# A change to a kernel

A Trainium2 kernel in Tile. Each change is traced through the code before it is run; then its result is given, and at the end why.

## The inputs

From the reference program:

~~~python
D_MODEL = 1024
BATCH = 1
SEQ = 2048
DEPTH = 1
GRID_W = 64
CTX_LEN = 256
ATTN_WIDTH = 512
N_HEADS = 8
N_KV_HEADS = 2
HEAD_DIM = ATTN_WIDTH // N_HEADS
KV_REP = N_HEADS // N_KV_HEADS
KV_WIDTH = N_KV_HEADS * HEAD_DIM
CONV_WIDTH = D_MODEL - ATTN_WIDTH
CONV_HEADS = 8
CONV_K = 3
MIX_WIDTH = ATTN_WIDTH + CONV_WIDTH
IN_COLS = ATTN_WIDTH + 2 * KV_WIDTH + 3 * CONV_WIDTH
ROPE_THETA = 10000.0
ROPE_AXIS_DIM = HEAD_DIM // 2
ROPE_FREQS = ROPE_AXIS_DIM // 2
Q_BLOCK = 128
N_GROUPS = 4
EXPERTS_PER_GROUP = 8
N_EXPERTS = N_GROUPS * EXPERTS_PER_GROUP
TOP_K = 2
D_EXPERT = 768
MOE_BLOCK = 128
N_MOD = 6
EPS = 1e-6
kernel_name = "hybrid_gqa_shortconv_hmoe_dit_block"
_drawn_inputs = setup_inputs
def setup_inputs(seed: int = 0) -> dict:
    key = jax.random.key(seed)
    ks = jax.random.split(key, 21)
    f32 = jnp.float32
    L, D = DEPTH, D_MODEL
    def nrm(k, shape, scale):
        return jax.random.normal(k, shape, f32) * scale
    return {
        "x": nrm(ks[0], (BATCH, SEQ, D), 1.0),
        "c": nrm(ks[1], (BATCH, D), 1.0),
        "ctx": nrm(ks[2], (BATCH, CTX_LEN, D), 1.0),
        "c_ctx": nrm(ks[3], (D,), 1.0),
        "w_mod": nrm(ks[4], (L, D, N_MOD * D), 0.5 * D ** -0.5),
        "b_mod": nrm(ks[5], (L, N_MOD * D), 0.02),
        "norm1_g": 1.0 + nrm(ks[6], (L, D), 0.02),
        "w_in": nrm(ks[7], (L, D, IN_COLS), D ** -0.5),
        "q_norm_g": 1.0 + nrm(ks[8], (L, HEAD_DIM), 0.02),
        "k_norm_g": 1.0 + nrm(ks[9], (L, HEAD_DIM), 0.02),
        "conv_w": nrm(ks[10], (L, CONV_K, CONV_WIDTH), CONV_K ** -0.5),
        "attn_out_g": 1.0 + nrm(ks[11], (L, ATTN_WIDTH), 0.02),
        "conv_out_g": 1.0 + nrm(ks[12], (L, CONV_WIDTH), 0.02),
        "w_out": nrm(ks[13], (L, MIX_WIDTH, D), MIX_WIDTH ** -0.5),
        "norm2_g": 1.0 + nrm(ks[14], (L, D), 0.02),
        "w_group": nrm(ks[15], (L, D, N_GROUPS), D ** -0.5),
        "w_router": nrm(ks[16], (L, D, N_EXPERTS), D ** -0.5),
        "w_gate": nrm(ks[17], (L, N_EXPERTS, D, D_EXPERT), D ** -0.5),
        "w_up": nrm(ks[18], (L, N_EXPERTS, D, D_EXPERT), D ** -0.5),
        "w_down": nrm(ks[19], (L, N_EXPERTS, D_EXPERT, D), D_EXPERT ** -0.5),
        "final_g": 1.0 + nrm(ks[20], (D,), 0.02),
    }
def setup_inputs(seed=0):
    import zlib
    import numpy as np
    out = dict(_drawn_inputs(seed))
    spreads = {}
    factors = {'ctx': 4.595,
     'norm1_g': 5.696,
     'q_norm_g': 8.0,
     'k_norm_g': 8.0,
     'attn_out_g': 8.0,
     'conv_out_g': 8.0,
     'norm2_g': 4.683,
     'final_g': 2.944}
    for name, (base, spread) in spreads.items():
        noise = np.random.default_rng([zlib.crc32(name.encode()), seed]).standard_normal(out[name].shape)
        drawn = base * np.exp(spread * noise) if base else spread * noise
        out[name] = __import__('jax').numpy.asarray(drawn.astype(out[name].dtype))
    for name, factor in factors.items():
        out[name] = (out[name] * factor).astype(out[name].dtype)
    return out
~~~

## The kernel

This version passes the check below. Parts that the changes do not touch are left out, as marked.

~~~python
from contextlib import ExitStack
import numpy as np
import concourse.bass as bass
import concourse.tile as tile
from concourse import mybir
from concourse._compat import with_exitstack
F32 = mybir.dt.float32
F32R = mybir.dt.float32r
F16 = mybir.dt.float16
BF = mybir.dt.bfloat16
I32 = mybir.dt.int32
AF = mybir.ActivationFunctionType
OP = mybir.AluOpType
AX = mybir.AxisListType
ET = mybir.EngineType
P = 128
D = 1024
S = 2048
CTX = 256
KT = D // P
NT = S // P
KEYS = CTX + S
HEADS = 8
KVH = 2
HD = 64
CONV = 512
NE = 32
NG = 4
DE = 768
FT = DE // P
EPS = 1e-6
# ... lines 32 to 39 stand in the diff
def tile_block(ctx: ExitStack, tc: tile.TileContext, x, c, ctxt, c_ctx, w_mod, b_mod, norm1_g, w_in,
               q_norm_g, k_norm_g, conv_w, attn_out_g, conv_out_g, w_out, norm2_g, w_group, w_router,
               w_gate, w_up, w_down, final_g, rope_c, rope_s, out, caps=CAPS, stop=None, dump=None):
    nc = tc.nc
    V, A, T, G = nc.vector, nc.scalar, nc.tensor, nc.gpsimd
    def bc(src, off, n, parts=P):
        return bass.AP(tensor=src.tensor, offset=src.offset + off, ap=[[0, parts], [1, n]])
    per = ctx.enter_context(tc.tile_pool(name="per", bufs=1))
# ... lines 48 to 53 stand in the diff
    h2d = dram.tile([ROWS, D], F32, name="h2d")
    lists = dram.tile([NE * S, 2], I32, name="lists")
    jp = per.tile([P, P], F32, name="jp")
    G.iota(jp, pattern=[[1, P]], base=0, channel_multiplier=-1, allow_small_or_imprecise_dtypes=True)
    ident = per.tile([P, P], F32, name="ident")
    V.tensor_scalar(ident, jp, 0.0, None, op0=OP.is_equal)
    upper = per.tile([P, P], BF, name="upper")
    V.tensor_scalar(upper, jp, 0.0, None, op0=OP.is_gt)
# ... lines 62 to 65 left out
    blk = per.tile([P, P], F32, name="blk")
# ... lines 67 to 70 left out
    G.iota(iota32, pattern=[[1, NE]], base=0, channel_multiplier=0, allow_small_or_imprecise_dtypes=True)
    tokid = per.tile([P, NT], I32, name="tokid")
    G.iota(tokid, pattern=[[P, NT]], base=0, channel_multiplier=1)
    mhalf = per.tile([P, 16], F32, name="mhalf")
    V.memset(mhalf, -0.5)
    e64 = per.tile([P, 1], F32, name="e64")
    V.memset(e64, HD * EPS)
    AB = per.tile([P, 2, 2, KT], F32, name="AB")
    cols = per.tile([P, 48], F32, name="cols")
# ... lines 80 to 82 left out
        V.tensor_scalar(var, ss, scale, EPS, op0=OP.mult, op1=OP.add)
# ... lines 84 to 86 left out
    with ExitStack() as st:
        p0 = st.enter_context(tc.tile_pool(name="m0", bufs=1))
        wm = st.enter_context(tc.tile_pool(name="wm", bufs=3))
        ps = st.enter_context(tc.tile_pool(name="mps", bufs=1, space=bass.MemoryType.PSUM))
# ... lines 91 to 123 left out
    def load_split(stage, wh, wl, src, k, n):
        s_ = stage.tile([P, n], F32, name="wst")
        nc.sync.dma_start(s_, src)
        A.copy(wh[:, k, :], s_)
        V.tensor_sub(wl[:, k, :], s_, wh[:, k, :].bitcast(F32))
# ... lines 129 to 131 left out
    kvp = kv.enter_context(tc.tile_pool(name="kv", bufs=1))
    k1T = kvp.tile([P, KVH, KEYS], F32R, name="k1T")
# ... lines 134 to 137 left out
    with ExitStack() as st:
        wp = st.enter_context(tc.tile_pool(name="qw", bufs=1))
        stg = st.enter_context(tc.tile_pool(name="qstg", bufs=2))
        xp = st.enter_context(tc.tile_pool(name="qx", bufs=3))
        sp = st.enter_context(tc.tile_pool(name="qs", bufs=2))
        hp = st.enter_context(tc.tile_pool(name="qh", bufs=2))
        qp = st.enter_context(tc.tile_pool(name="qq", bufs=2))
        pp = st.enter_context(tc.tile_pool(name="qps", bufs=1, space=bass.MemoryType.PSUM))
        NQ = 768
        wh = wp.tile([P, KT, NQ], F32R, name="wh")
        wl = wp.tile([P, KT, NQ], F32R, name="wl")
# ... lines 149 to 177 left out
                hf = sp.tile([P, CH], F32, name="hf")
# ... lines 179 to 204 left out
            pq = pp.tile([P, 512], F32, name="pq", bufs=2) if lat else None
# ... lines 206 to 212 left out
        def head_norm(pq, pk, tt, lat):
# ... lines 214 to 233 left out
                zr = qp.tile([P, 10, HD], F32, name="zr")
# ... lines 235 to 243 left out
            if lat:
                qs = qp.tile([P, 8, 2, HD], F32R, name="qs")
# ... lines 246 to 248 left out
        def stacks(ks, qs, tt, lat):
            kt = tt + 2 if lat else tt
            tp = pp.tile([P, 2, 2, P], F32, name="tq", bufs=2)
# ... lines 252 to 256 left out
            if lat:
                qt = qp.tile([P, 8, P], F32, name="qt", bufs=1)
                for hb in range(2):
                    tq = pp.tile([P, 4, P], F32, name="tq", bufs=2)
# ... lines 261 to 264 left out
        xs = norm_load(-1)
# ... lines 266 to 268 left out
        xs = norm_load(0)
        pend = None
        for ch in range(-1, NCH):
            hh, hl = hcur
            lat = ch >= 0
            for j in range(CH // P):
                tt = max(ch, 0) * 2 + j
                z = project(hh, hl, j, lat)
                nw = head_norm(*z, tt, lat)
                if j == 0 and ch + 1 < NCH:
                    hcur = norm_T(xs, ch + 1)
                    if ch + 2 < NCH:
                        xs = norm_load(ch + 2)
                if pend is not None:
                    stacks(*pend)
                pend = (*nw, tt, lat)
        stacks(*pend)
        vm = qp.tile([P, 1], F32, name="vm")
        V.tensor_reduce(vm, vmx, axis=AX.X, op=OP.max)
# ... lines 288 to 293 left out
        V.tensor_scalar(vm2.bitcast(I32), vm2.bitcast(I32), 0x7F800000, None, op0=OP.bitwise_and)
# ... lines 295 to 298 left out
        V.tensor_scalar(eps_l, pb, 1024.0, None, op0=OP.mult)
# ... lines 300 to 311 left out
    with ExitStack() as st:
        qp = st.enter_context(tc.tile_pool(name="aq", bufs=3))
        ep = st.enter_context(tc.tile_pool(name="ae", bufs=3))
        sm = st.enter_context(tc.tile_pool(name="asm", bufs=2))
        op_ = st.enter_context(tc.tile_pool(name="ao", bufs=1))
        mp = st.enter_context(tc.tile_pool(name="amod", bufs=1))
        wp = st.enter_context(tc.tile_pool(name="cw", bufs=1))
        hp = st.enter_context(tc.tile_pool(name="ch", bufs=2))
        cp = st.enter_context(tc.tile_pool(name="cc", bufs=1))
# ... lines 321 to 327 stand in the diff
            cq, h = u
            q1[u] = qp.tile([P, QC], F32R, name="q1")
            q2[u] = qp.tile([HD + 1, QC], F32R, name="q2")
            qs = slice(cq * QC, (cq + 1) * QC)
            nc.sync.dma_start(q1[u].bitcast(F32), qTd[:, h, qs])
            nc.sync.dma_start(q2[u][0:HD].bitcast(F32), qTd[0:HD, h, qs])
        def max_piece(u, j, i):
            h = u[1]
# ... lines 336 to 343 stand in the diff
            V.tensor_reduce(m, rowmax[u], axis=AX.X, op=OP.max, negate=True)
            tq = pp.tile([P, 512], F32, name="ms")
            T.transpose(tq[0:4, 0:P], m, ident)
            mr = sm.tile([4, P], F32R, name="mr")
            V.tensor_scalar(mr, tq[0:4, 0:P], LIFT, None, op0=OP.add)
            nc.sync.dma_start(q2[u][HD:HD + 1, :].rearrange("a (j s) -> a j s", j=4).bitcast(F32), mr.bitcast(F32))
        pring, oraw = {}, {}
        def scores(u, d):
            g = u[1] // 4
            pf = ep.tile([P, 2, QC], F32, name="pf", bufs=2)
            ph = ep.tile([P, 2, QC], F16, name="ph")
            pl = ep.tile([P, 2, QC], F16, name="pl")
            for i in range(2):
                k = 2 * d + i
                ks = slice(k * P, (k + 1) * P)
                p_ = pp.tile([P, QC], F32, name="st", bufs=2)
# ... lines 360 to 365 left out
        def values(u, d):
# ... lines 367 to 370 left out
            po = oraw[u]
# ... lines 372 to 385 left out
        def finish_q(cq, j):
# ... lines 387 to 396 left out
            V.scalar_tensor_tensor(var, ss, 1.0 / HD, l2, op0=OP.mult, op1=OP.add)
            r = sm.tile([P, HEADS], F32, name="orr")
            G.tensor_tensor(r, var, mhalf[:, :HEADS], op=OP.pow)
# ... lines 400 to 402 left out
        def finish_t(cq, j, on):
            qt = cq * 4 + j
            tq = pp.tile([P, 512], F32, name="ms")
            oT = op_.tile([P, 4, P], F32, name="oT", bufs=2)
            for k in range(4):
                T.transpose(tq[:, k * P:(k + 1) * P], on[:, 2 * k:2 * k + 2].rearrange("p h d -> p (h d)"), ident)
# ... lines 409 to 416 stand in the diff
            for half in range(2):
                wh = wp.tile([P, KT, 6 * P], F32R, name="cwh")
                wl = wp.tile([P, KT, 6 * P], F32R, name="cwl")
                for k in range(KT):
                    s_ = cp.tile([P, 3, 2 * P], F32, name="cst")
                    nc.sync.dma_start(s_, w_in[0, k * P:(k + 1) * P, 768:2304].rearrange(
                        "p (j t) -> p j t", j=3)[:, :, half * 256:half * 256 + 256])
                    sv = s_.rearrange("p j t -> p (j t)")
                    A.copy(wh[:, k, :], sv)
                    V.tensor_sub(wl[:, k, :], sv, wh[:, k, :].bitcast(F32))
                    if half and k % 2:
                        yield
                def load_h(ch):
                    hh = hp.tile([P, KT, CH], F32R, name="hh")
                    hl = hp.tile([P, KT, CH], F32R, name="hl")
                    nc.sync.dma_start(hh.rearrange("p k t -> p (k t)").bitcast(F32), hs[ch, 0])
# ... lines 433 to 455 stand in the diff
                for ch in range(NCH):
                    hh, hl = nxt
                    if ch + 1 < NCH:
                        nxt = load_h(ch + 1)
                    cur = []
                    for c2 in range(2):
                        ct = half * 2 + c2
                        vb = cp.tile([P, CH + 2], F32, name=f"vb{c2}", bufs=2)
                        gb = cp.tile([P, CH + 1], F32, name=f"gb{c2}", bufs=2)
                        if prev is None:
# ... lines 466 to 494 left out
                for c2 in range(2):
# ... lines 496 to 498 left out
                    ct = half * 2 + c2
                    y, y2 = finish(ct, ve, prev[c2][1][:, CH:CH + 1], 1, S - 1, 0)
                    norm(ct, y, y2, 1, S - 1, 0)
        def mod2():
            for i in range(8):
# ... lines 504 to 513 left out
                pb = pp.tile([P, 512], F32, name="ms")
                T.matmul(pb[0:1, :], ones_f[:, 0:1], a, start=True, stop=True)
                br = mp.tile([1, 512], F32, name="br")
                nc.sync.dma_start(br, b_mod[0:1, cs])
                V.tensor_add(br, br, pb[0:1, :])
                nc.sync.dma_start(modrow[0:1, i * 512:(i + 1) * 512], br)
        mg, cg = mod2(), conv_gen()
        NU = len(units)
        for u in units[:2]:
            load_q(u)
# ... lines 524 to 530 stand in the diff
        for n, u in enumerate(units):
            if n + 2 < NU:
                load_q(units[n + 2])
            nx = units[n + 1] if n + 1 < NU else None
# ... lines 535 to 546 stand in the diff
                        finish_unit(units[n - 1])
                        if units[n - 1][1] == HEADS - 1:
                            tail += [(units[n - 1][0], j) for j in range(4)]
                else:
                    values(u, d - 1)
# ... lines 552 to 557 stand in the diff
        finish_unit(units[-1])
        for j in range(4):
            finish_t(units[-1][0], j, finish_q(units[-1][0], j))
        for _ in cg:
            pass
        for _ in mg:
            pass
    kv.close()
    if stop == "conv":
        nc.sync.dma_start(dump, mixT[4:8].rearrange("a p s -> (a p) s"))
        return
# ... lines 569 to 588 stand in the diff
        mp = st.enter_context(tc.tile_pool(name="om", bufs=2))
# ... lines 590 to 644 stand in the diff
            for b in range(2):
                tq = pp.tile([P, 4, P], F32, name="tq", bufs=2)
                for k in range(4):
                    T.transpose(tq[:, k, :], h2[:, (b * 4 + k) * P:(b * 4 + k + 1) * P], ident)
                A.copy(hT[:, b * 4:b * 4 + 4], tq)
            pl = pp.tile([P, NG + NE], F32, name="pl")
            for k in range(KT):
                T.matmul(pl, hT[:, k, :], wr[:, k, :], start=(k == 0), stop=(k == KT - 1))
            L = sp.tile([P, NG + NE], F32, name="L")
            V.tensor_copy(L, pl)
            def softmax(src, n, tag):
# ... lines 656 to 662 left out
                p_ = sp.tile([P, n], F32, name=tag + "p")
# ... lines 664 to 678 left out
            gw, goh = first_max(gp, NG, "gm")
# ... lines 680 to 711 left out
            slot = sp.tile([P, NE], F32, name="slot")
            V.tensor_add(slot, pr, base_e)
            for i in range(2):
                jk = sp.tile([P, NE], F32, name=f"jk{i}")
                df = sp.tile([P, 1], F32, name=f"df{i}")
                V.scalar_tensor_tensor(jk, slot, 1.0, OH[i], op0=OP.mult, op1=OP.mult, accum_out=df)
                di = sp.tile([P, 1], I32, name=f"di{i}")
                V.tensor_copy(di, df)
                w_ = G.indirect_dma_start(out=lists[:, :], out_offset=bass.IndirectOffsetOnAxis(ap=di[:, :1], axis=0),
                                          in_=ent[i], in_offset=None)
                for o in lw[1:]:
# ... lines 723 to 738 stand in the diff
        T.matmul(pc[0:NE, 0:1], ohacc, ones_f[:, 0:1], start=True, stop=True)
        T.matmul(pc[:, 64:64 + NE], ones_f, ohacc, start=True, stop=True)
        G.iota(cn[:, 0:1], pattern=[[0, 1]], base=0, channel_multiplier=1, allow_small_or_imprecise_dtypes=True)
        V.tensor_copy(cn[:, 1:2], pc[0:NE, 0:1])
        keyc = rt.tile([NE, 1], F32, name="keyc")
        V.scalar_tensor_tensor(keyc, cn[:, 1:2], float(NE), cn[:, 0:1], op0=OP.mult, op1=OP.subtract)
        keyr = rt.tile([NE, NE], F32, name="keyr")
        V.scalar_tensor_tensor(keyr, pc[0:NE, 64:64 + NE], float(NE), iota32[0:NE, :], op0=OP.mult, op1=OP.subtract)
        gtm = rt.tile([NE, NE], F32, name="gtm")
        rank = rt.tile([NE, 1], F32, name="rank")
        V.tensor_scalar(gtm, keyr, keyc, None, op0=OP.is_gt)
        V.tensor_reduce(rank, gtm, axis=AX.X, op=OP.add)
# ... lines 751 to 757 left out
        V.scalar_tensor_tensor(jk, R, 1.0, capr, op0=OP.mult, op1=OP.mult, accum_out=capc)
        ovf = rt.tile([NE, 1], F32, name="ovf")
        V.tensor_sub(ovf, cn[:, 1:2], capc)
        V.tensor_scalar(ovf, ovf, 0.0, 127.0, op0=OP.max, op1=OP.add)
        nbi = rt.tile([NE, 1], I32, name="nbi")
        V.tensor_copy(nbi, ovf)
        V.tensor_scalar(nbi, nbi, 7, None, op0=OP.arith_shift_right)
# ... lines 765 to 768 left out
        pd = pp.tile([P, 512], F32, name="tq", bufs=2)
# ... lines 770 to 774 left out
        G.iota(iob, pattern=[[1, MAXBLK]], base=0, channel_multiplier=0, allow_small_or_imprecise_dtypes=True)
# ... lines 776 to 781 left out
        off2 = rt.tile([NE, MAXBLK], F32, name="off2")
        V.scalar_tensor_tensor(off2, off, capc, b2, op0=OP.add, op1=OP.mult)
        pe = pp.tile([P, 512], F32, name="tq", bufs=2)
        T.matmul(pe[0:1, 0:NE], cn[:, 0:1], R, start=True, stop=True)
        T.matmul(pe[0:1, 32:32 + MAXBLK], cn[:, 0:1], b2, start=True, stop=True)
        T.matmul(pe[0:1, 96:96 + MAXBLK], ones_f[0:NE, 0:1], off2, start=True, stop=True)
        T.matmul(pe[0:1, 160:161], ones_f[0:NE, 0:1], nb, start=True, stop=True)
        tab = rt.tile([1, 161], I32, name="tab")
        V.tensor_copy(tab, pe[0:1, 0:161])
    if stop == "route":
        nc.sync.dma_start(dump[0:S, :], acc[0:S, :])
# ... lines 793 to 805 stand in the diff
                n = min(P, C - o)
                t = ip.tile([P, 2], I32, name=f"il{i}")
                row = e * S + o if start is None else e * S + start + o
# ... lines 809 to 897 stand in the diff
        sp = st.enter_context(tc.tile_pool(name="fs", bufs=4))
        fg = wp.tile([P, D], F32, name="fg")
        nc.scalar.dma_start(fg, bc(final_g, 0, D))
        o2 = out.rearrange("b s d -> (b s) d")
        for tt in range(NT):
            xt = xp.tile([P, D], F32, name="xt")
            nc.sync.dma_start(xt, acc[tt * P:(tt + 1) * P, :])
            ss = sp.tile([P, 1], F32, name="ss")
            o = xp.tile([P, D], F32, name="o")
            A.activation(o, xt, AF.Square, accum_out=ss)
            r = rstd_of(sp, ss, 1, 1.0 / D, "nf")
# ... lines 909 to 921 left out
def kernel(**inputs):
# ... lines 923 to 926 left out
    for name in _INS:
        a = np.ascontiguousarray(inputs[name])
        arrays[f"in_{name}_dram"] = a
        args.append(nc.dram_tensor(f"in_{name}_dram", a.shape, mybir.dt.from_np(a.dtype), kind="ExternalInput").ap())
    for name, a in zip(("rope_c", "rope_s"), _rope_tables()):
        arrays[f"in_{name}_dram"] = a
        args.append(nc.dram_tensor(f"in_{name}_dram", a.shape, F32, kind="ExternalInput").ap())
    args.append(nc.dram_tensor("out_0_dram", (1, S, D), F32, kind="ExternalOutput").ap())
# ... lines 935 to 938 left out
~~~

## The check

Each version is built for the chip and then run in the instruction-level simulator with its race detector on. The run must end, and the outputs must be finite and agree with the reference within bounds. A version can fail by a data race, a semaphore race, a deadlock, NaN or inf, wrong values, a read of memory that it has not written, or a refusal by the build. The simulator fills memory that was never written with NaN and refuses most reads of bytes that still belong to an earlier tile. Tile gives a tile its slot at its first write; tiles of one tag take their slots in the order in which the code first writes them, while other ready work may be reordered; a deadlock over slots is found when the kernel is built. The race detector takes semaphore waits and drains, with what follows from them, as order. Queue order serves between TensorE's matmuls and transposes, except in the row-tile case below; on another engine it does not order a compute instruction's write after an earlier compute instruction's read, whatever the distance. It also counts as data races, when nothing orders them, two engines on one PSUM bank and 32-partition quadrant, reads included; two matmuls from different row tiles of one tiling mode into one bank and quadrant; and two Pool instructions in which different Q7 cores both read or both write the same 16 partitions, the cores being counted from each operand's start partition. A wait on an engine's compute instruction covers its earlier compute instructions. Most reads of SBUF or PSUM bytes last written under another tensor's name are refused, padding included.

## Change 1, to the kernel above

~~~diff
--- before.py
+++ after.py
@@ -32,8 +32,10 @@
 CH = 256
 NCH = S // CH
 LIFT = 8.0
-CAPS = [208, 192, 184, 176, 176, 168, 168, 160, 160, 160, 152, 152, 152, 152, 144, 144,
-        144, 144, 136, 136, 136, 136, 128, 128, 128, 128, 128, 128, 128, 128, 128, 128]
+CAPS = [208, 200, 176, 172, 168, 164, 160, 156, 152, 152, 148, 144, 140, 140, 136, 136, 132, 132] + [128] * 14
+PLAN = [r for i in range(14) for r in (i, 18 + i)] + [14, 15, 16, 17]
+WS, XS = 4096.0, 2.0 ** -8
+RS = WS * XS
 ROWS = S + P
 MAXBLK = 64
 @with_exitstack
@@ -48,6 +50,8 @@
     dram = ctx.enter_context(tc.tile_pool(name="dram", bufs=1, space=bass.MemoryType.DRAM))
     hs = dram.tile([NCH, 2, P, KT * CH], F32, name="hs")
     qTd = dram.tile([P, HEADS, S], F32, name="qTd")
+    cvss = dram.tile([CONV // HD, S], F32, name="cvss")
+    cvrs = dram.tile([CONV // HD, S], F32, name="cvrs")
     modrow = dram.tile([1, 4 * D], F32, name="modrow")
     mixT = dram.tile([KT, P, S], F32, name="mixT")
     acc = dram.tile([ROWS, D], F32, name="acc")
@@ -321,7 +325,7 @@
         pp = st.enter_context(tc.tile_pool(name="aps", bufs=1, space=bass.MemoryType.PSUM))
         QC = 512
         NKT = KEYS // P
-        PIECES = [(0, 512), (512, 512), (1024, 512), (1536, 512), (2048, 256)]
+        PIECES = [(0, 1024), (1024, 1024), (2048, 256)]
         units = [(cq, h) for cq in range(S // QC) for h in range(HEADS)]
         q1, q2, rowmax = {}, {}, {}
         def load_q(u):
@@ -336,8 +340,10 @@
             o, n = PIECES[i]
             if j == 0 and i == 0:
                 rowmax[u] = sm.tile([P, 4, len(PIECES)], F32, name="mx")
-            p_ = pp.tile([P, 512], F32, name="mxp", bufs=2)
-            T.matmul(p_[:, :n], q1[u][:, j * P:(j + 1) * P], k1T[:, h // 4, o:o + n], start=True, stop=True)
+            p_ = pp.tile([P, 1024], F32, name="mxp")
+            for b in range(0, n, 512):
+                w = min(512, n - b)
+                T.matmul(p_[:, b:b + w], q1[u][:, j * P:(j + 1) * P], k1T[:, h // 4, o + b:o + b + w], start=True, stop=True)
             V.tensor_reduce(rowmax[u][:, j, i:i + 1], p_[:, :n], axis=AX.X, op=OP.max)
         def max_done(u):
             m = sm.tile([P, 4], F32, name="m")
@@ -409,8 +415,6 @@
             for k in range(4):
                 A.activation(oT[:, k, :], tq[:, k * P:(k + 1) * P], AF.Copy, scale=cols[:, 24 + k:25 + k])
             nc.sync.dma_start(mixT[0:4, :, qt * P:(qt + 1) * P].rearrange("k p s -> p k s"), oT)
-        g8 = wp.tile([P, 4], F32, name="g8")
-        V.tensor_scalar(g8, cols[:, 28:32], 8.0, None, op0=OP.mult)
         NPC = 8
         def conv_gen():
             cnt = 0
@@ -433,23 +437,21 @@
                     nc.sync.dma_start(hl.rearrange("p k t -> p (k t)").bitcast(F32), hs[ch, 1])
                     return hh, hl
                 def finish(ct, vb, gb, n, t0, lo):
-                    t1 = cp.tile([P, CH], F32, name="t1")
+                    t1 = cp.tile([P, CH], F32, name="t1", bufs=2)
                     V.tensor_scalar(t1[:, :n], vb[:, 0:n], cols[:, 32 + ct:33 + ct], None, op0=OP.mult)
                     V.scalar_tensor_tensor(t1[:, :n], vb[:, 1:n + 1], cols[:, 36 + ct:37 + ct], t1[:, :n], op0=OP.mult, op1=OP.add)
                     V.scalar_tensor_tensor(t1[:, :n], vb[:, 2:n + 2], cols[:, 40 + ct:41 + ct], t1[:, :n], op0=OP.mult, op1=OP.add)
                     V.tensor_mul(t1[:, :n], t1[:, :n], gb[:, 0:n])
+                    nc.sync.dma_start(mixT[4 + ct, :, t0 + lo:t0 + n], t1[:, lo:n])
                     y2 = cp.tile([P, CH], F32, name="y2")
                     A.activation(y2[:, :n], t1[:, :n], AF.Square)
                     return t1, y2
                 def norm(ct, y, y2, n, t0, lo):
                     pq = pp.tile([P, 512], F32, name="ms")
-                    T.matmul(pq[:, :n], blk, y2[:, :n], start=True, stop=True)
-                    rt = cp.tile([P, CH], F32, name="rt")
-                    A.activation(rt[:, :n], pq[:, :n], AF.Sqrt, bias=e64)
-                    V.reciprocal(rt[:, :n], rt[:, :n])
-                    o = cp.tile([P, CH], F32, name="co", bufs=2)
-                    V.scalar_tensor_tensor(o[:, :n], y[:, :n], g8[:, ct:ct + 1], rt[:, :n], op0=OP.mult, op1=OP.mult)
-                    nc.sync.dma_start(mixT[4 + ct, :, t0 + lo:t0 + n], o[:, lo:n])
+                    T.matmul(pq[0:2, :n], blk[:, 0:P:HD], y2[:, :n], start=True, stop=True)
+                    sr = cp.tile([2, CH], F32, name="sr", bufs=2)
+                    A.copy(sr[:, :n], pq[0:2, :n])
+                    nc.sync.dma_start(cvss[2 * ct:2 * ct + 2, t0 + lo:t0 + n], sr[:, lo:n])
                 prev = None
                 nxt = load_h(0)
                 later = []
@@ -524,7 +526,7 @@
         work = [(j, i) for j in range(4) for i in range(len(PIECES))]
         for j, i in work:
             max_piece(units[0], j, i)
-            if i == 4:
+            for _ in range(2):
                 next(cg, None)
         max_done(units[0])
         tail = []
@@ -535,12 +537,11 @@
             todo = list(work) if nx else []
             for d in range(NKT // 2):
                 scores(u, d)
-                for _ in range(3):
-                    if todo:
-                        max_piece(nx, *todo.pop(0))
+                if todo:
+                    max_piece(nx, *todo.pop(0))
+                next(cg, None)
                 if d == 7 and nx:
                     max_done(nx)
-                next(cg, None)
                 if d == 0:
                     if n:
                         values(units[n - 1], NKT // 2 - 1)
@@ -552,6 +553,8 @@
                 if tail and d % 2 == 1:
                     c_, j_ = tail.pop(0)
                     finish_t(c_, j_, finish_q(c_, j_))
+                if d < 5 and todo:
+                    max_piece(nx, *todo.pop(0))
                 if d % 3 == 2:
                     next(mg, None)
         values(units[-1], NKT // 2 - 1)
@@ -569,20 +572,14 @@
     if stop == "attn":
         nc.sync.dma_start(dump, mixT[0:4].rearrange("a p s -> (a p) s"))
         return
-    late = ctx.enter_context(tc.tile_pool(name="late", bufs=1))
-    bcm = late.tile([P, 4, D], F32, name="bcm")
-    for i in range(4):
-        nc.scalar.dma_start(bcm[:, i], bass.AP(tensor=modrow.tensor, offset=modrow.offset + i * D, ap=[[0, P], [1, D]]))
-    with tc.tile_pool(name="g2p", bufs=1) as g2p:
-        g2 = g2p.tile([P, D], F32, name="g2")
-        nc.scalar.dma_start(g2, bc(norm2_g, 0, D))
-        V.scalar_tensor_tensor(bcm[:, 2], bcm[:, 2], 1.0, g2, op0=OP.add, op1=OP.mult)
     GT1, SH2, SC2, GT2 = 0, 1, 2, 3
     rt = ctx.enter_context(tc.tile_pool(name="rt", bufs=1))
     ohacc = rt.tile([P, NE], F32, name="ohacc")
     V.memset(ohacc, 0.0)
     base_e = rt.tile([P, NE], F32, name="base_e")
     V.tensor_scalar(base_e, iota32, float(S), None, op0=OP.mult)
+    gt2r = rt.tile([P, D], F32, name="gt2r")
+    gt2c = rt.tile([P, KT], F32, name="gt2c")
     with ExitStack() as st:
         wp = st.enter_context(tc.tile_pool(name="ow", bufs=1))
         stg = st.enter_context(tc.tile_pool(name="ostg", bufs=2))
@@ -590,55 +587,79 @@
         xp = st.enter_context(tc.tile_pool(name="ox", bufs=2))
         sp = st.enter_context(tc.tile_pool(name="os", bufs=2))
         pp = st.enter_context(tc.tile_pool(name="ops", bufs=1, space=bass.MemoryType.PSUM))
+        cs_ = sp.tile([P, P], F32, name="cs_", bufs=1)
+        nc.sync.dma_start(cs_, cvss.rearrange("h (a b) -> (h a) b", b=P))
+        A.activation(cs_, cs_, AF.Sqrt, bias=e64)
+        V.reciprocal(cs_, cs_)
+        V.tensor_scalar(cs_, cs_, 8.0, None, op0=OP.mult)
+        nc.sync.dma_start(cvrs.rearrange("h (a b) -> (h a) b", b=P), cs_)
+        bcm = wp.tile([P, 3, D], F32, name="bcm")
+        woh = wp.tile([P, KT, D], F32R, name="woh")
+        wol = wp.tile([P, KT, D], F32R, name="wol")
+        def load_mix(tt):
+            ts = slice(tt * P, (tt + 1) * P)
+            mf = mp.tile([P, KT, P], F32, name="mf")
+            nc.sync.dma_start(mf, mixT[:, :, ts].rearrange("k p s -> p k s"))
+            rb = mp.tile([P, 4, P], F32, name="rb")
+            for i in range(2):
+                nc.sync.dma_start(rb[i * HD:(i + 1) * HD], bass.AP(
+                    tensor=cvrs.tensor, offset=cvrs.offset + i * S + tt * P, ap=[[0, HD], [2 * S, 4], [1, P]]))
+            return mf, rb
+        def split_mix(mf, rb):
+            for k in range(4):
+                V.scalar_tensor_tensor(mf[:, 4 + k], mf[:, 4 + k], cols[:, 28 + k:29 + k], rb[:, k], op0=OP.mult, op1=OP.mult)
+            mh = mp.tile([P, KT, P], F32R, name="mh")
+            ml = mp.tile([P, KT, P], F32R, name="ml")
+            A.copy(mh, mf)
+            V.tensor_sub(ml, mf, mh.bitcast(F32))
+            return mh, ml
+        mixes = {0: load_mix(0), 1: load_mix(1)}
+        for i in range(3):
+            nc.scalar.dma_start(bcm[:, i], bass.AP(tensor=modrow.tensor, offset=modrow.offset + i * D, ap=[[0, P], [1, D]]))
+        nc.scalar.dma_start(gt2r, bass.AP(tensor=modrow.tensor, offset=modrow.offset + 3 * D, ap=[[0, P], [1, D]]))
+        nc.scalar.dma_start(gt2c, bass.AP(tensor=modrow.tensor, offset=modrow.offset + 3 * D, ap=[[1, P], [P, KT]]))
+        for k in range(KT):
+            load_split(stg, woh, wol, w_out[0, k * P:(k + 1) * P, :], k, D)
+            if k == 2:
+                sp_ = split_mix(*mixes[0])
+        g2 = sp.tile([P, D], F32, name="g2", bufs=1)
+        nc.scalar.dma_start(g2, bc(norm2_g, 0, D))
+        V.scalar_tensor_tensor(bcm[:, 2], bcm[:, 2], 1.0, g2, op0=OP.add, op1=OP.mult)
+        V.tensor_scalar(gt2r, gt2r, 1.0 / RS, None, op0=OP.mult)
+        V.tensor_scalar(gt2c, gt2c, 1.0 / RS, None, op0=OP.mult)
         pre = wp.tile([P, 4, P, 2], I32, name="pre")
-        V.memset(pre, 0)
+        G.memset(pre, 0)
         G.iota(pre[:, :, :, 0], pattern=[[0, 4], [1, P]], base=S, channel_multiplier=0)
         lw = [nc.scalar.dma_start(lists.rearrange("(p r) c -> p (r c)", p=P), pre.rearrange("p a b c -> p (a b c)"))]
         zr = wp.tile([P, D], F32, name="zr")
-        V.memset(zr, 0.0)
+        G.memset(zr, 0.0)
         nc.scalar.dma_start(acc[S:ROWS, :], zr)
         nc.scalar.dma_start(h2d[S:ROWS, :], zr)
         wr = wp.tile([P, KT, NG + NE], F32, name="wr")
         nc.scalar.dma_start(wr[:, :, 0:NG], w_group[0].rearrange("(k p) n -> p k n", p=P))
         nc.scalar.dma_start(wr[:, :, NG:], w_router[0].rearrange("(k p) n -> p k n", p=P))
-        woh = wp.tile([P, KT, D], F32R, name="woh")
-        wol = wp.tile([P, KT, D], F32R, name="wol")
-        def load_mix(ch):
-            mf = mp.tile([P, KT, CH], F32, name="mf")
-            nc.sync.dma_start(mf, mixT[:, :, ch * CH:(ch + 1) * CH].rearrange("k p s -> p k s"))
-            mh = mp.tile([P, KT, CH], F32R, name="mh")
-            ml = mp.tile([P, KT, CH], F32R, name="ml")
-            for q in range(4):
-                qs = slice(2 * q, 2 * q + 2)
-                A.copy(mh[:, qs], mf[:, qs])
-                V.tensor_sub(ml[:, qs], mf[:, qs], mh[:, qs].bitcast(F32))
-            return mh, ml
-        cur = load_mix(0)
-        for k in range(KT):
-            load_split(stg, woh, wol, w_out[0, k * P:(k + 1) * P, :], k, D)
-        def proj(mh, ml, j, tt):
-            tk = slice(j * P, (j + 1) * P)
+        def proj(mh, ml, tt):
             xt = xp.tile([P, D], F32, name="xt")
             nc.sync.dma_start(xt, x2[tt * P:(tt + 1) * P, :])
             po = [pp.tile([P, 512], F32, name=f"po{n}", bufs=2) for n in range(2)]
             for k in range(KT):
                 for i, (m_, w_) in enumerate(((mh, woh), (mh, wol), (ml, woh))):
                     for n in range(2):
-                        T.matmul(po[n], m_[:, k, tk], w_[:, k, n * 512:(n + 1) * 512],
+                        T.matmul(po[n], m_[:, k], w_[:, k, n * 512:(n + 1) * 512],
                                  start=(k == 0 and i == 0), stop=(k == KT - 1 and i == 2))
             xn = xp.tile([P, D], F32, name="xn")
             for n in range(2):
                 cs = slice(n * 512, (n + 1) * 512)
                 V.tensor_mul(xn[:, cs], po[n], bcm[:, GT1, cs])
             V.tensor_add(xn, xn, xt)
-            nc.scalar.dma_start(acc[tt * P:(tt + 1) * P, :], xn)
+            nc.sync.dma_start(acc[tt * P:(tt + 1) * P, :], xn)
             ss = sp.tile([P, 1], F32, name="ss")
             h2 = xp.tile([P, D], F32, name="h2")
             A.activation(h2, xn, AF.Square, accum_out=ss)
             r = rstd_of(sp, ss, 1, 1.0 / D, "n2")
             V.scalar_tensor_tensor(h2, xn, r, bcm[:, SC2], op0=OP.mult, op1=OP.mult)
             V.tensor_add(h2, h2, bcm[:, SH2])
-            nc.scalar.dma_start(h2d[tt * P:(tt + 1) * P, :], h2)
+            nc.sync.dma_start(h2d[tt * P:(tt + 1) * P, :], h2)
             return h2
         def route(h2, tt):
             hT = xp.tile([P, KT, P], F32, name="hT")
@@ -723,16 +744,16 @@
                     tc.declare_no_dep(w_.ins, o.ins, reason="every entry has its own row")
                 lw.append(w_)
         pend = None
-        for ch in range(NCH):
-            mh, ml = cur
-            if ch + 1 < NCH:
-                cur = load_mix(ch + 1)
-            for j in range(2):
-                tt = ch * 2 + j
-                h2 = proj(mh, ml, j, tt)
-                if pend is not None:
-                    route(*pend)
-                pend = (h2, tt)
+        for tt in range(NT):
+            cur = sp_
+            if tt + 2 < NT:
+                mixes[tt + 2] = load_mix(tt + 2)
+            h2 = proj(*cur, tt)
+            if tt + 1 < NT:
+                sp_ = split_mix(*mixes.pop(tt + 1))
+            if pend is not None:
+                route(*pend)
+            pend = (h2, tt)
         route(*pend)
         cn = rt.tile([NE, 2], F32, name="cn")
         pc = pp.tile([P, 512], F32, name="tq", bufs=2)
@@ -793,13 +814,62 @@
         nc.sync.dma_start(dump[S:2 * S, :], h2d[0:S, :])
         return
     with ExitStack() as st:
-        wp = st.enter_context(tc.tile_pool(name="ew", bufs=2))
+        rp = st.enter_context(tc.tile_pool(name="er", bufs=4))
+        wp = st.enter_context(tc.tile_pool(name="ew", bufs=4))
         ip = st.enter_context(tc.tile_pool(name="ei", bufs=3))
-        xp = st.enter_context(tc.tile_pool(name="ex", bufs=2))
-        sp = st.enter_context(tc.tile_pool(name="es", bufs=1))
-        yp = st.enter_context(tc.tile_pool(name="ey", bufs=2))
+        xp = st.enter_context(tc.tile_pool(name="ex", bufs=1))
+        sp = st.enter_context(tc.tile_pool(name="es", bufs=2))
         pp = st.enter_context(tc.tile_pool(name="eps", bufs=1, space=bass.MemoryType.PSUM))
         CM = max(max(caps), P)
+        HE = DE // 2
+        PW = KT * HE
+        def piece_src(e, i):
+            if i < 4:
+                src = (w_gate, w_up)[i % 2][0, bass.ds(e, 1)].rearrange("a (k p) n -> p (a k) n", p=P)
+                return src[:, :, (i // 2) * HE:(i // 2 + 1) * HE], KT, HE
+            src = w_down[0, bass.ds(e, 1)].rearrange("a (k p) n -> p (a k) n", p=P)
+            return src[:, :, (i - 4) * 512:(i - 3) * 512], FT, 512
+        class Stream:
+            def __init__(self, es):
+                self.todo = [(e, i) for e in es for i in range(6)]
+                self.raw, self.ready, self.nload, self.nsplit, self.part = {}, {}, 0, 0, 0
+                self.used = 0
+            def load(self):
+                while self.nload < len(self.todo) and self.nload < self.nsplit + 4:
+                    e, i = self.todo[self.nload]
+                    src, k, n = piece_src(e, i)
+                    t = rp.tile([P, PW], F32, name="raw")
+                    nc.sync.dma_start(t.rearrange("p (k n) -> p k n", k=k), src)
+                    self.raw[self.nload] = (t, k, n)
+                    self.nload += 1
+            def step(self):
+                q = self.nsplit
+                if q >= len(self.todo) or q >= self.used + 4:
+                    return False
+                self.load()
+                t, k, n = self.raw[q]
+                if self.part == 0:
+                    self.ready[q] = (wp.tile([P, PW], F32R, name="whi"), wp.tile([P, PW], F16, name="wlo"))
+                hi, lo = self.ready[q]
+                sl = slice(self.part * PW // 3, (self.part + 1) * PW // 3)
+                A.activation(hi[:, sl], t[:, sl], AF.Copy, scale=WS)
+                V.scalar_tensor_tensor(lo[:, sl], t[:, sl], WS, hi[:, sl].bitcast(F32), op0=OP.mult, op1=OP.subtract)
+                self.part += 1
+                if self.part == 3:
+                    self.part = 0
+                    del self.raw[q]
+                    self.nsplit += 1
+                    self.load()
+                return True
+            def get(self, q):
+                while self.nsplit <= q:
+                    assert self.step()
+                hi, lo = self.ready[q]
+                k, n = (KT, HE) if q % 6 < 4 else (FT, 512)
+                return [t.rearrange("p (k n) -> p k n", k=k) for t in (hi, lo)]
+            def done(self, q):
+                del self.ready[q]
+                self.used = q + 1
         def load_list(e, C, start=None):
             il = []
             for i, o in enumerate(range(0, C, P)):
@@ -809,89 +879,188 @@
                 nc.sync.dma_start(t[:n, :], lists[bass.ds(row, n), :])
                 il.append((t, o, n))
             return il
-        def load_w(e):
-            w = []
-            for i, (src, kt, n) in enumerate(((w_gate, KT, DE), (w_up, KT, DE), (w_down, FT, D))):
-                t = wp.tile([P, kt, n], F32, name=f"w{i}")
-                nc.sync.dma_start(t, src[0, bass.ds(e, 1)].rearrange("a (k p) n -> p (a k) n", p=P))
-                w.append(t)
-            return w
         def gather(il):
             xg = []
             for i, (t, o, n) in enumerate(il):
-                g_ = xp.tile([P, D], F32, name=f"xg{i}", bufs=1)
+                g_ = xp.tile([P, D], F32, name=f"xg{i}", bufs=2 - i)
                 G.indirect_dma_start(out=g_[:n, :], out_offset=None, in_=h2d[:, :],
                                      in_offset=bass.IndirectOffsetOnAxis(ap=t[:n, 0:1], axis=0))
                 xg.append(g_)
             return xg
         def transposes(il, xg, C):
-            xT = xp.tile([P, KT, CM], F32, name="xT")
+            xT = xp.tile([P, KT, 2 * CM], F32R, name="xT")
+            x16 = xp.tile([P, KT, CM], F16, name="x16")
             for (t, o, n), g_ in zip(il, xg):
                 for b in range(2):
+                    bs = slice(b * 4, b * 4 + 4)
                     tq = pp.tile([P, 4, P], F32, name="tq", bufs=2)
                     for k in range(4):
                         T.transpose(tq[:, k, :n], g_[:n, (b * 4 + k) * P:(b * 4 + k + 1) * P], ident[:n, :n])
-                    (A.copy if b else V.tensor_copy)(xT[:, b * 4:b * 4 + 4, o:o + n], tq[:, :, :n])
-            return xT
-        def gate_up(xT, w, C):
-            aT = xp.tile([P, FT, CM], F32, name="aT", bufs=1)
-            for f in range(FT):
-                fs = slice(f * P, (f + 1) * P)
-                pg = pp.tile([P, CM], F32, name="pg", bufs=2)
-                pu = pp.tile([P, CM], F32, name="pu", bufs=2)
-                for w_, p_ in ((w[0], pg), (w[1], pu)):
-                    for k in range(KT):
-                        T.matmul(p_[:, :C], w_[:, k, fs], xT[:, k, :C], start=(k == 0), stop=(k == KT - 1))
-                sg = yp.tile([P, CM], F32, name="sg", bufs=1)
-                A.activation(sg[:, :C], pg[:, :C], AF.Silu)
-                V.tensor_mul(aT[:, f, :C], pu[:, :C], sg[:, :C])
-            return aT
-        def down(aT, w, C):
-            yT = sp.tile([P, KT, CM], F32, name="yT")
-            for d in range(KT):
-                py = pp.tile([P, CM], F32, name="pg", bufs=2)
-                for f in range(FT):
-                    T.matmul(py[:, :C], w[2][:, f, d * P:(d + 1) * P], aT[:, f, :C], start=(f == 0), stop=(f == FT - 1))
-                (A.copy if d % 2 else V.tensor_copy)(yT[:, d, :C], py[:, :C])
+                    hi = xT[:, bs, o:o + n]
+                    A.activation(hi, tq[:, :, :n], AF.Copy, scale=XS)
+                    V.scalar_tensor_tensor(xT[:, bs, C + o:C + o + n], tq[:, :, :n], XS, hi.bitcast(F32), op0=OP.mult, op1=OP.subtract)
+                    G.tensor_copy(x16[:, bs, o:o + n], hi.bitcast(F32))
+            return xT, x16
+        def wide_gate_up(xs, ws, q0, C):
+            xT, x16 = xs
+            aT = xp.tile([P, FT, 2 * CM], F32R, name="aT")
+            a16 = xp.tile([P, FT, CM], F16, name="a16")
+            for hf in range(2):
+                gw, uw = ws.get(q0 + 2 * hf), ws.get(q0 + 2 * hf + 1)
+                for f3 in range(3):
+                    f = hf * 3 + f3
+                    fs = slice(f3 * P, (f3 + 1) * P)
+                    ps = []
+                    for (wh, wl), tag in ((gw, "pg"), (uw, "pu")):
+                        p_ = pp.tile([P, 512], F32, name=tag, bufs=2)
+                        for k in range(KT):
+                            T.matmul(p_[:, :2 * C], wh[:, k, fs], xT[:, k, :2 * C], start=(k == 0), stop=False, skip_group_check=True)
+                        for k in range(KT):
+                            T.matmul(p_[:, :C], wl[:, k, fs], x16[:, k, :C], start=False, stop=(k == KT - 1), skip_group_check=True)
+                        ps.append(p_)
+                    t = []
+                    for i, p_ in enumerate(ps):
+                        a = sp.tile([P, CM], F32, name=f"t{i}")
+                        A.copy(a[:, :C], p_[:, C:2 * C])
+                        V.tensor_add(a[:, :C], a[:, :C], p_[:, :C])
+                        t.append(a)
+                    A.activation(t[0][:, :C], t[0][:, :C], AF.Silu, scale=1.0 / RS)
+                    V.scalar_tensor_tensor(t[1][:, :C], t[1][:, :C], XS / RS, t[0][:, :C], op0=OP.mult, op1=OP.mult)
+                    hi = aT[:, f, 0:C]
+                    A.copy(hi, t[1][:, :C])
+                    V.tensor_sub(aT[:, f, C:2 * C], t[1][:, :C], hi.bitcast(F32))
+                    G.tensor_copy(a16[:, f, :C], hi.bitcast(F32))
+                    for _ in range(2):
+                        ws.step()
+                ws.done(q0 + 2 * hf)
+                ws.done(q0 + 2 * hf + 1)
+            return aT, a16
+        def wide_down(as_, ws, q0, C):
+            aT, a16 = as_
+            yT = xp.tile([P, KT, CM], F32, name="yT")
+            for b in range(2):
+                wh, wl = ws.get(q0 + 4 + b)
+                for d4 in range(4):
+                    d = b * 4 + d4
+                    ds_ = slice(d4 * P, (d4 + 1) * P)
+                    py = pp.tile([P, 512], F32, name=("pg", "pu")[d % 2], bufs=2)
+                    for f in range(FT):
+                        T.matmul(py[:, :2 * C], wh[:, f, ds_], aT[:, f, :2 * C], start=(f == 0), stop=False, skip_group_check=True)
+                    for f in range(FT):
+                        T.matmul(py[:, :C], wl[:, f, ds_], a16[:, f, :C], start=False, stop=(f == FT - 1), skip_group_check=True)
+                    t = sp.tile([P, CM], F32, name="t2")
+                    A.activation(t[:, :C], py[:, C:2 * C], AF.Copy, scale=gt2c[:, d:d + 1])
+                    V.scalar_tensor_tensor(yT[:, d, :C], py[:, :C], gt2c[:, d:d + 1], t[:, :C], op0=OP.mult, op1=OP.add)
+                    if d % 2:
+                        ws.step()
+                ws.done(q0 + 4 + b)
             return yT
-        def combine(il, yT):
-            for i, (t, o, n) in enumerate(il):
-                y = yp.tile([P, D], F32, name=f"y{i}", bufs=1)
+        def scatter(t, n, y):
+            G.indirect_dma_start(out=acc[:, :], out_offset=bass.IndirectOffsetOnAxis(ap=t[:n, 0:1], axis=0),
+                                 in_=y[:n, :], in_offset=None, compute_op=OP.add)
+        def wide_out(il, yT):
+            for t, o, n in il:
+                y = sp.tile([P, D], F32, name="y")
                 for b in range(2):
                     tq = pp.tile([P, 4, P], F32, name="ty", bufs=2)
                     for k in range(4):
                         T.transpose(tq[:n, k, :], yT[:, b * 4 + k, o:o + n], ident)
-                    V.scalar_tensor_tensor(y[:n, b * 512:(b + 1) * 512], tq[:n].rearrange("p k s -> p (k s)"),
-                                           t[:n, 1:2].bitcast(F32), bcm[:n, GT2, b * 512:(b + 1) * 512],
-                                           op0=OP.mult, op1=OP.mult)
-                G.indirect_dma_start(out=acc[:, :], out_offset=bass.IndirectOffsetOnAxis(ap=t[:n, 0:1], axis=0),
-                                     in_=y[:n, :], in_offset=None, compute_op=OP.add)
-        lists_r, ws, xgs = {}, {}, {}
-        def fetch(r):
-            e = nc.sync.value_load(tab[0:1, r:r + 1], min_val=0, max_val=NE - 1)
-            lists_r[r] = load_list(e, caps[r])
-            xgs[r] = gather(lists_r[r])
-            ws[r] = load_w(e)
+                    A.activation(y[:n, b * 512:(b + 1) * 512], tq[:n].rearrange("p k s -> p (k s)"), AF.Copy,
+                                 scale=t[:n, 1:2].bitcast(F32))
+                scatter(t, n, y)
+        def block_gate_up(xs, ws, q0, between):
+            xT, x16 = xs
+            aT = xp.tile([P, FT, 2 * CM], F32R, name="aT")
+            a16 = xp.tile([P, FT, CM], F16, name="a16")
+            def turn(hf, a):
+                tq = pp.tile([P, 4, P], F32, name="ty", bufs=2)
+                for f3 in range(3):
+                    T.transpose(tq[:, f3, :], a[:, f3 * P:(f3 + 1) * P], ident)
+                fs = slice(hf * 3, hf * 3 + 3)
+                hi = aT[:, fs, 0:P]
+                A.copy(hi, tq[:, 0:3])
+                V.tensor_sub(aT[:, fs, P:2 * P], tq[:, 0:3], hi.bitcast(F32))
+                G.tensor_copy(a16[:, fs, 0:P], hi.bitcast(F32))
+            acts = []
+            for hf in range(2):
+                ps = []
+                for i, tag in enumerate(("pg", "pu")):
+                    q = q0 + 2 * hf + i
+                    wh, wl = ws.get(q)
+                    p_ = pp.tile([P, 512], F32, name=tag, bufs=2)
+                    for k in range(KT):
+                        T.matmul(p_[:, :HE], xT[:, k, 0:P], wh[:, k], start=(k == 0), stop=False)
+                        T.matmul(p_[:, :HE], xT[:, k, P:2 * P], wh[:, k], start=False, stop=False)
+                        if k == 3:
+                            ws.step()
+                    for k in range(KT):
+                        T.matmul(p_[:, :HE], x16[:, k, 0:P], wl[:, k], start=False, stop=(k == KT - 1))
+                    ws.step()
+                    ws.step()
+                    ws.done(q)
+                    ps.append(p_)
+                sg = sp.tile([P, HE], F32, name="sg")
+                A.activation(sg, ps[0][:, :HE], AF.Silu, scale=1.0 / RS)
+                V.scalar_tensor_tensor(sg, ps[1][:, :HE], XS / RS, sg, op0=OP.mult, op1=OP.mult)
+                acts.append(sg)
+                if hf:
+                    turn(0, acts[0])
+            nx = between()
+            turn(1, acts[1])
+            return (aT, a16), nx
+        def block_down(il, as_, ws, q0):
+            aT, a16 = as_
+            (t, o, n), = il
+            y = sp.tile([P, D], F32, name="y")
+            for b in range(2):
+                wh, wl = ws.get(q0 + 4 + b)
+                py = pp.tile([P, 512], F32, name=("pg", "pu")[b], bufs=2)
+                for f in range(FT):
+                    T.matmul(py, aT[:, f, 0:P], wh[:, f], start=(f == 0), stop=False)
+                    T.matmul(py, aT[:, f, P:2 * P], wh[:, f], start=False, stop=False)
+                    if f % 3 == 2:
+                        ws.step()
+                for f in range(FT):
+                    T.matmul(py, a16[:, f, 0:P], wl[:, f], start=False, stop=(f == FT - 1))
+                ws.step()
+                V.scalar_tensor_tensor(y[:, b * 512:(b + 1) * 512], py, t[:, 1:2].bitcast(F32),
+                                       gt2r[:, b * 512:(b + 1) * 512], op0=OP.mult, op1=OP.mult)
+                ws.done(q0 + 4 + b)
+            scatter(t, n, y)
+        es = [nc.sync.value_load(tab[0:1, r:r + 1], min_val=0, max_val=NE - 1) for r in PLAN]
+        ws = Stream(es)
+        lst, xgs = {}, {}
+        def fetch(i):
+            if i < NE:
+                lst[i] = load_list(es[i], caps[PLAN[i]])
+                xgs[i] = gather(lst[i])
+        def prepare(i):
+            return transposes(lst[i], xgs.pop(i), caps[PLAN[i]]) if i < NE else None
         fetch(0)
-        xT = transposes(lists_r[0], xgs[0], caps[0])
-        for r in range(NE):
-            C = caps[r]
-            if r + 1 < NE:
-                fetch(r + 1)
-            aT = gate_up(xT, ws[r], C)
-            if r + 1 < NE:
-                xT = transposes(lists_r[r + 1], xgs[r + 1], caps[r + 1])
-            yT = down(aT, ws[r], C)
-            combine(lists_r[r], yT)
+        ws.load()
+        xs = prepare(0)
+        late = []
+        for i, r in enumerate(PLAN):
+            C, q0 = caps[r], 6 * i
+            fetch(i + 1)
+            if C > P:
+                as_ = wide_gate_up(xs, ws, q0, C)
+                xs = prepare(i + 1)
+                yT = wide_down(as_, ws, q0, C)
+                wide_out(lst[i], yT)
+            else:
+                as_, xs = block_gate_up(xs, ws, q0, lambda: prepare(i + 1))
+                block_down(lst[i], as_, ws, q0)
         engines = [ET.SP, ET.DVE, ET.PE, ET.Activation, ET.Pool]
         nblk = nc.values_load(tab[0:1, 160:161], min_val=0, max_val=MAXBLK, engines=engines)
         with tc.For_i(0, nblk, 1) as i:
             e = nc.sync.value_load(tab[0:1, bass.ds(i + 32, 1)], min_val=0, max_val=NE - 1)
             s0 = nc.sync.value_load(tab[0:1, bass.ds(i + 96, 1)], min_val=0, max_val=S - P)
             il = load_list(e, P, start=s0)
-            w = load_w(e)
-            xT = transposes(il, gather(il), P)
-            combine(il, down(gate_up(xT, w, P), w, P))
+            ws = Stream([e])
+            xs = transposes(il, gather(il), P)
+            as_, _ = block_gate_up(xs, ws, 0, lambda: None)
+            block_down(il, as_, ws, 0)
     with ExitStack() as st:
         wp = st.enter_context(tc.tile_pool(name="fw", bufs=1))
         xp = st.enter_context(tc.tile_pool(name="fx", bufs=4))
~~~

### Trace

1. The hunks in order.
- Constants: new `CAPS` (18 ranks above 128, 14 at 128), `PLAN`, `WS`, `XS`, `RS` = 16.
- DRAM tiles `cvss`, `cvrs`, each [8, 2048].
- `PIECES` goes from 5 pieces to 3; `rowmax` becomes [P, 4, 3].
- `max_piece`: `mxp` becomes one [P, 1024] tile, two banks, one slot.
- `g8` removed.
- Conv `finish` writes `t1` (bufs 2) to `mixT`; `norm` writes the sums `sr` to `cvss`.
- First-unit loop: two `next(cg)` per piece.
- Main loop: `max_piece` calls rescheduled around `max_done`.
- Pool `late` removed; `gt2r`, `gt2c` in `rt`; `bcm` has 3 rows.
- Out-projection: `cs_`, `cvrs`, `rb`, `split_mix`, 128-token tiles, `G.memset`, DMA queues changed.
- Projection loop runs over `tt`.
- Experts: `Stream`, tags `raw`, `whi`, `wlo`, F32R/F16 splits, wide and block paths, overflow loop.

2. Are all pieces traced before `max_done(nx)`? `work` has 4 × 3 = 12 entries. `NKT // 2` = 9. One pop per d at the top gives 8 by d = 7. `if d < 5 and todo` gives 5 more at d = 0..4. After d = 4 ten are popped, d = 5 and d = 6 take the last two. `rowmax[nx]` is complete before d == 7.

3. `mxp`. Piece 0 writes `p_[:, 0:512]` and `p_[:, 512:1024]`, one bank each, each with `start=True`. Piece 2 writes 256 columns and reduces `p_[:, :256]`. Keys reach 2048 + 256 = 2304 = `KEYS`. Two banks replace 2 × 1 bank, so the pool total is unchanged.

4. Conv sums. `blk[:, 0:P:HD]` picks columns 0 and 64, giving `pq[0:2, :n]`; `A.copy` reads only those. `cvss` rows `2*ct:2*ct+2` for ct = 0..3 cover 8 rows, over the same range `t0 + lo:t0 + n` as `mixT`. The final `norm(ct, y, y2, 1, S - 1, 0)` fills column 2047. The callers in lines 466 to 494 are left out. The deferred `norm` reads `y2` as before and no longer reads `t1`. `for _ in cg` drains the generator before `cs_` is loaded.

5. `cs_` and `rb`. `(h a) b` with h = 8, a = 16 gives 128 rows. The value is 8 / sqrt(ss + 64·EPS), the old `g8`/`rt` product without the gain, which `split_mix` applies from `cols[:, 28 + k]`. For `rb`, half i, index k reads row 2k + i at token offset `tt*P`: the head of partitions i·64.. of conv tile k. The raw AP carries `tensor=cvrs.tensor`, the same tensor that the rearranged write names, so the read-after-write is tracked on it. Slots: `mf` has 2; `load_mix(tt + 2)` takes the slot of tile tt, whose last reader `split_mix` was traced one trip earlier. `mh`, `ml` for tt + 1 are traced after `proj(tt)`, two live. No cycle.

6. `gt2c`. The line is `nc.scalar.dma_start(gt2c, bass.AP(..., ap=[[1, P], [P, KT]]))`. Element (p, k) is `modrow[3D + p + 128k]`, which is the right column for output dimension d·128 + p. The last dim has step 128 and count 8, so it is not contiguous. The Trainium skill, page "DMA: Bandwidth & Descriptors", states that a non-contiguous last dim lowers to one descriptor per element and should be rearranged. Here that is 1024 four-byte runs, 64 per engine, far below the 65,535 limit. Every other printed DMA ends in a unit step, but for the one-column writes (n = 1) to `mixT` and `cvss`. The call passes no option permitting the strided form. Whether the builder refuses it, the Trainium skill does not say; how `cols` was loaded is left out. The question stays open as a possible refusal.

7. `Stream` counters. A step runs only when `nsplit < used + 4`, matching `ew` bufs 4; a load only when `nload < nsplit + 4`, matching `er` bufs 4. Wide expert, q0 = 0: `get(0)`, `get(1)` give nsplit 2. Six steps split pieces 2 and 3, nsplit 4, used 2. At hf = 1 six steps split 4 and 5, used 4. In `wide_down`, two steps per b: piece 6 parts 0, 1, then part 2 and piece 7 part 0. The following block expert: `get(6)` ready; used 6. `get(q)` asserts only if nsplit ≥ used + 4 with nsplit ≤ q, but q ≤ used + 1 at every call. Slot of piece q + 4 is taken only after `done(q)`, which follows its last matmul. With `Stream([e])`, steps return False at q = 6. `PW` = 3072 = 6 × 512 fits both piece shapes.

8. Activation tags. `xT`, `x16`, `aT`, `yT` have one slot. `prepare(i + 1)` is traced after all gate/up matmuls of i in both paths. `xg0` has 2 slots, `xg1` one; `fetch(i + 1)` follows `prepare(i)`. `il0` has 3 slots with two live. `sg` has two live in 2 slots, and both `turn` calls follow the gate matmuls. No slot cycle appears.

9. PSUM groups. `2 * C` ≤ 416 fits a bank. The first matmul has `start=True` and writes `:2C`; the `wl` matmuls add onto `:C`, whose bits are set. `A.copy` from `p_[:, C:2*C]` precedes `V.tensor_add`, which reads `a` and so waits on it. Banks: `tq`, `pg`, `pu`, `ty`, 2 each, 8 in all. Each VectorE instruction has at most one PSUM input; `G.tensor_copy` reads `hi` in SBUF.

10. Block path indices. C = 128 puts the low part at `xT[:, bs, 128:256]`, read as `P:2*P`. All rows are written since n = 128. Wide path with C = 132: blocks (0, 128) and (128, 4) fill `0:132` and `132:264`.

11. Scales. Gate sum = RS·g, and `scale=1.0 / RS` undoes it. `a` carries XS, the down sum carries RS, and `gt2c`/`gt2r` hold 1/RS. Weights × 4096 are near 128, and their residues sit in the F16 range. `h2` × 2^-8 is near 0.02; `a` × 2^-8 is of order 0.1 to a few. No overflow. The F16 rounding touches only the residue term. Non-transpose matmuls of F32R and F16 share one fp32 group; each has matching operand dtypes.

12. SBUF in the expert phase, per partition: `raw` 48 KiB, `whi` 48, `wlo` 24, `xg` 12, `xT` 13, `x16` 3.25, `aT` 9.75, `a16` 2.4, `yT` 6.5, `t0..t2` 4.9, `y` 8, `sg` 3, `gt2r` 4: about 187 KiB plus `per` and `rt`. That stays under about 208.

13. Registers. `es` holds 32 `value_load` results on the sync engine at once, live through the expert loop, each also feeding address arithmetic. The old code loaded one per `fetch`. The register count is not given; the Trainium skill does not say. An allocation failure at build is possible.

14. Weighing. No race, slot cycle, unwritten read or scale error follows from the printed lines. Two build risks remain, both met before any simulation: the element-strided `gt2c` DMA without any option, traced first, and the 32 live registers. Neither is closed by a printed line. Together with the tight SBUF total they outweigh a clean pass, so the forecast is a refusal at build, most likely at the `gt2c` load.

Verdict before the run: the build refuses it (chance of passing: 40 in 100).

### Result

The version passed the check.

## Why change 1 passed

A near version read memory that it had not written, or went out of bounds:

~~~text
RuntimeError: Attempt to read data for sbuf tensor mx_3195 (id: 499) accessed memory that's potentially conflicting with
  - wl_233 (line 152, id: 38)
~~~

From that version to this one:

~~~diff
--- before.py
+++ after.py
@@ -554,5 +554,5 @@
                     c_, j_ = tail.pop(0)
                     finish_t(c_, j_, finish_q(c_, j_))
-                if d % 2 and todo:
+                if d < 5 and todo:
                     max_piece(nx, *todo.pop(0))
                 if d % 3 == 2:
~~~

The tightest place is the schedule that fills `rowmax[nx]` before `max_done(nx)` reduces all of it. The rule comes from the code: `work` has 4 × 3 = 12 entries, and all must be traced before `if d == 7 and nx: max_done(nx)`. The pop at the top of the trip supplies at most 8 (d = 0..7), so the pop at the bottom must supply 4 before d = 7. `if d < 5 and todo` supplies 5: ten entries are gone after d = 4, the last two at d = 5 and d = 6.

The near version has `if d % 2 and todo`. It fires at d = 1, 3, 5 before `max_done`, so 8 + 3 = 11 entries are written. Entry (3, 2) is popped at the bottom of d = 7, after the reduce. `V.tensor_reduce(m, rowmax[u], ...)` is therefore likely the refused read of `mx_3195`, at `[:, 3, 2]`. The unit is likely `units[1]`: `units[0]` is filled completely by its own loop, and the second `mx` slot had no earlier `mx` owner. Those bytes were last written as `wl_233`, likely the `wl` weight tile of the closed `qw` pool, and the check refuses such a read. On a chip a stale word would enter the row maximum (not run).

The trace in hindsight. Step 2 counted the pops correctly and closed the real risk. Step 14 went wrong: "Neither is closed by a printed line. Together with the tight SBUF total they outweigh a clean pass". It rested the verdict on unknown builder behaviour.

Step 6 says "The call passes no option permitting the strided form", assuming that such an option is needed; none is printed. The Trainium skill, page "DMA: Bandwidth & Descriptors", says such a DMA lowers to one descriptor per element, which names a cost and no refusal, and 1024 runs over 16 engines are 64 each against 65,535.

Step 13 held a register limit below what 32 `value_load` results need to be possible, with no count given, and step 14 weighed it as a risk. Both constructs stand in the passing version and were built.

Counting the "tight" SBUF total against a pass goes against step 12, which found that it fits: its sum recounts to about 187 KiB of about 208, before `per` and the rest of `rt`. With no printed fault found, the forecast should have been a pass.

To carry over. When a change reschedules pops from a work list around a fixed consumer such as `max_done` at d == 7, count only the pops traced before the consumer's line, including their position within that trip. Here, a small element-strided plain DMA between two Tile tiles (`gt2c` and `modrow`), far below the descriptor limit, was no ground for forecasting a refusal.
